# A change to a kernel

A Trainium2 kernel in raw Bass. Each change is traced through the code before it is run; then its result is given, and at the end why.

## The inputs

From the reference program:

~~~python
D_MODEL = 1024
BATCH = 1
SEQ = 1024
DEPTH = 2
DEC_BATCH = 8
DEC_SEQ = 4
PAST_LEN = 2048
PAGE_SIZE = 128
N_A_LAYERS = DEPTH // 2
N_B_LAYERS = DEPTH - N_A_LAYERS
SSM_GROUP = 16
SSM_GROUPS = D_MODEL // SSM_GROUP
SSM_STATE = 64
DT_MIN = 1e-3
DT_MAX = 1e-1
HEAD_DIM = 64
HEADS_PER_BRANCH = D_MODEL // HEAD_DIM
KV_HEADS_PER_BRANCH = 4
Q_PER_KV = HEADS_PER_BRANCH // KV_HEADS_PER_BRANCH
BRANCHES = ((128, 1), (512, 4), (2048, 16))
N_BRANCH = len(BRANCHES)
Q_WIDTH = N_BRANCH * HEADS_PER_BRANCH * HEAD_DIM
KV_WIDTH = N_BRANCH * 2 * KV_HEADS_PER_BRANCH * HEAD_DIM
ATTN_OUT = HEADS_PER_BRANCH * HEAD_DIM
D_FF = 4 * D_MODEL
ROPE_THETA = 10000.0
NORM_EPS = 1e-6
MAX_Q_BLOCK = 128
kernel_name = "yoco_s5_dilated_swa_decode_step"
~~~

The reference program's inputs, by name, type and shape:

~~~text
x_prompt: float32 [1, 1024, 1024]
x_sample: float32 [8, 4, 1024]
cache_kv_w128: float32 [8, 128, 2, 4, 64]
cache_kv_w512: float32 [8, 512, 2, 4, 64]
cache_kv_w2048: float32 [8, 2048, 2, 4, 64]
state_ssm_re: float32 [1, 8, 64, 64]
state_ssm_im: float32 [1, 8, 64, 64]
norm_mix: float32 [2, 1024]
norm_ffn: float32 [2, 1024]
ssm_a_re: float32 [1, 64, 64]
ssm_a_im: float32 [1, 64, 64]
ssm_log_dt: float32 [1, 64]
ssm_b_re: float32 [1, 64, 64, 16]
ssm_b_im: float32 [1, 64, 64, 16]
ssm_c_re: float32 [1, 64, 16, 64]
ssm_c_im: float32 [1, 64, 16, 64]
ssm_d: float32 [1, 1024]
w_glu: float32 [1, 1024, 2048]
kv_norm: float32 [1024]
w_kv: float32 [1024, 1536]
w_q: float32 [1, 1024, 3072]
w_o: float32 [1, 1024, 1024]
w_up: float32 [2, 1024, 4096]
w_down: float32 [2, 4096, 1024]
final_norm: float32 [1024]
~~~

## The kernel

This version passes the check below. Parts that the changes do not touch are left out, as marked.

~~~python
import concourse.bass as bass
from concourse import mybir
from contextlib import ExitStack
F32 = mybir.dt.float32
F32R = mybir.dt.float32r
ACT = mybir.ActivationFunctionType
ALU = mybir.AluOpType
AX = mybir.AxisListType
D = 1024
SEQ = 1024
NS, TS = 8, 4
NSMP = NS * TS
NT = SEQ + NSMP
KT = D // 128
TG, TW = 3, NT // 3
G, PST, GC = 64, 64, 16
NQ = G // 2
L = 8
NCH = SEQ // L
FF = 4 * D
HD = 64
NKV = 4
EPS = 1e-6
BR = ((128, 1), (512, 4), (2048, 16))
NTT = SEQ // 128
NEG = -1.0e30
H_AT = 0
RS_AT = H_AT + KT * NT * 4
TMP_AT = RS_AT + NT * 4
SMALL_AT = TMP_AT + 2 * NT * 4
# ... lines 31 to 33 left out
HIDL_AT = HIDH_AT + 4 * NT * 4
RAW_AT = HIDL_AT + 4 * NT * 4
# ... lines 36 to 38 left out
class Signals:
    def __init__(self, m, phase):
        self.m, self.phase = m, phase
    def __call__(self, name):
        sem = self.m.nc.alloc_semaphore(name=f"{self.phase}_{name}")
        self.m.used.append(sem)
        return sem
# ... lines 46 to 61 left out
        self.ps = ctx.enter_context(nc.psum_tensor("PS", [128, 8, 512], F32))
        self.h = self.at("H", [128, KT, NT], F32, H_AT)
        self.rs = self.at("RS", [128, NT], F32, RS_AT)
        self.tmp = self.at("TMP", [128, 2, NT], F32, TMP_AT)
        self.ident = self.at("IDENT", [128, 128], F32, SMALL_AT)
        self.ones = self.at("ONES", [128, 128], F32R, SMALL_AT + 512)
        self.gain = self.at("GAIN", [128, 7, KT], F32, SMALL_AT + 1024)
# ... lines 69 to 71 left out
        self.hidh = self.at("HIDH", [128, 4, NT], F32R, HIDH_AT)
        self.hidl = self.at("HIDL", [128, 4, NT], F32R, HIDL_AT)
        self.raw = self.at("RAW", [128, 2, 2048], F32, RAW_AT)
        self.wh = self.at("WH", [128, 2, 2048], F32R, WH_AT)
        self.wl = self.at("WL", [128, 2, 2048], F32R, WL_AT)
# ... lines 77 to 80 left out
    def at(self, name, shape, dt, offset):
        return self.nc.alloc_sbuf_tensor_at(name, shape, dt, offset=self.base + offset)
    def dram(self, name, shape):
        return self.nc.dram_tensor(name, shape, F32).ap()
class Ahead:
    def __init__(self, nc, m, sig, loads):
        self.nc, self.m, self.loads = nc, m, loads
        self.w_in, self.w_hi, self.w_lo = [sig("w_in0"), sig("w_in1")], sig("w_hi"), sig("w_lo")
        self.per_slot = 16 * len([s for s, _, _ in loads if s == 0])
    def load(self, sp, slot=None):
        for at, dst, src in self.loads:
            if slot is None or at == slot:
                sp.dma_start(dst, src).then_inc(self.w_in[at], 16)
    def hi(self, act, slot=None):
        for s in range(2) if slot is None else (slot,):
            act.wait_ge(self.w_in[s], self.per_slot)
            self.nc.scalar.activation(self.m.wh[:, s, :], self.m.raw[:, s, :], ACT.Copy).then_inc(self.w_hi, 1)
    def lo(self, dve, slot=None):
        for s in range(2) if slot is None else (slot,):
            dve.wait_ge(self.w_hi, s + 1)
            self.nc.vector.tensor_tensor(self.m.wl[:, s, :], self.m.raw[:, s, :], f32(self.m.wh[:, s, :]),
                                         ALU.subtract).then_inc(self.w_lo, 1)
G_MIX0, G_MIX1, G_FFN0, G_FFN1, G_KV, G_FIN, G_SKIP = range(7)
def f32(ap):
    return ap.bitcast(F32)
class Norm:
    def __init__(self, nc, m, gain, at, frees=0, sums=0):
# ... lines 108 to 110 left out
        self.x_free, self.x_hi, self.x_lo, self.squared, self.gathered, self.parts, self.summed, self.mean, self.final = m.norm_signals
        self.nc, self.m, self.gain, self.n = nc, m, gain, m.norms
        m.norms += 1
        self.at8, self.at7, self.at2, self.frees, self.sums = KT * self.n, (KT - 1) * self.n, 2 * self.n, frees, sums
        self.sq = m.at(f"SQ{self.n}", [128, 2, NT], F32, at)
        self.sqr = m.at(f"SQR{self.n}", [128, 2, NT], F32R, at)
    def hi(self, act, k):
        scale = 1.0 if self.gain is None else self.m.gain[:, self.gain, k:k + 1]
        self.nc.scalar.activation(self.m.xh[:, k, :], self.m.h[:, k, :], ACT.Copy, scale=scale).then_inc(self.x_hi, 1)
# ... lines 120 to 130 left out
    def square(self, act, k):
        if k >= 2:
            act.wait_ge(self.gathered, self.at7 + k - 1)
        self.nc.scalar.activation(self.sq[:, 0 if k else 1, :], self.m.h[:, k, :], ACT.Square).then_inc(self.squared, 1)
    def gather(self, dve, k):
        if k == 0:
            return
        dve.wait_ge(self.squared, self.at8 + k + 1)
        if k >= 2:
            dve.wait_ge(self.gathered, self.at7 + k - 1)
        self.nc.vector.tensor_tensor(self.sq[:, 1, :], self.sq[:, 1, :], self.sq[:, 0, :], ALU.add).then_inc(self.gathered, 1)
    def split_sum(self, dve):
        dve.wait_ge(self.gathered, self.at7 + KT - 1)
        self.nc.vector.tensor_copy(self.sqr[:, 0, :], self.sq[:, 1, :]).then_inc(self.parts, 1)
        dve.wait_ge(self.parts, self.at2 + 1)
        self.nc.vector.tensor_tensor(self.sqr[:, 1, :], self.sq[:, 1, :], f32(self.sqr[:, 0, :]), ALU.subtract).then_inc(self.parts, 1)
# ... lines 147 to 153 left out
def product(nc, m, bank, wh, wl, xh, xl, kn, sem, ready=None, freed=None, ts=range(TG)):
    for k in range(kn):
        if ready:
            ready(k)
        for t in ts:
            c = slice(t * TW, (t + 1) * TW)
            out = m.ps[:, bank + t, 0:TW]
            nc.tensor.matmul(out, wh(k), xh[:, k, c], start=(k == 0), stop=False)
            nc.tensor.matmul(out, wh(k), xl[:, k, c], start=False, stop=False)
        for t in ts:
            c = slice(t * TW, (t + 1) * TW)
            mm = nc.tensor.matmul(m.ps[:, bank + t, 0:TW], wl(k), xh[:, k, c], start=False, stop=(k == kn - 1))
# ... lines 166 to 169 left out
def banks(m, s):
    return m.ps[:, 3 * s:3 * s + 3, 0:TW]
def cols3(ap):
    return ap.rearrange("p (t c) -> p t c", t=TG)
def mlp_ahead(nc, m, phase, w_up):
    up_v = w_up.rearrange("(k p) n -> p k n", p=128)
    return Ahead(nc, m, Signals(m, phase), [(j, m.raw[:, j, :].rearrange("p (k n) -> p k n", k=KT),
                                             up_v[:, :, 256 * j:256 * j + 256]) for j in range(2)])
def mlp_phase(nc, m, block, phase, ahead, norm, free, w_up, w_down, tail):
    NC_ = FF // 512
    up_v = w_up.rearrange("(k p) n -> p k n", p=128)
    down_v = w_down.rearrange("(k p) n -> p k n", p=128)
    sig = Signals(m, phase)
    w_in, w_hi, w_lo, done = ahead.w_in, ahead.w_hi, ahead.w_lo, sig("done")
# ... lines 184 to 190 stand in the diff
            src = up_v[:, :, bass.ds(c * 512 + 256 * j, 256)]
            dst = raw.rearrange("p (k n) -> p k n", k=KT)
        else:
            src = down_v[:, bass.ds(c * 4, 4), 512 * (j - 2):512 * (j - 1)]
            dst = raw.rearrange("p (k n) -> p k n", k=4)
        sp.dma_start(dst, src).then_inc(w_in[j % 2], 16)
    def is_last(c):
        return isinstance(c, int) and c == NC_ - 1
    @block.sync
    def _(sp):
        def body(c):
            for j in range(4):
                if is_last(c) and j >= 2:
                    continue
                sp.wait_ge(w_lo, 4 * c + j + 1)
                load(sp, c + (j + 2) // 4, (j + 2) % 4)
        peeled(sp, NC_, body)
        tail.load(sp)
    @block.scalar
    def _(act):
        def split_hi(c, j):
            act.wait_ge(w_in[j % 2], 16 * (2 * c + j // 2) + 16)
            nc.scalar.activation(m.wh[:, j % 2, :], m.raw[:, j % 2, :], ACT.Copy).then_inc(w_hi, 1)
        def body(c):
            for j in range(4):
                if j < 2:
                    for i in (2 * j, 2 * j + 1):
                        act.wait_ge(done, 12 * c + i + 1)
                        if i or not isinstance(c, int) or c:
                            act.wait_ge(sq, 4 * c + i)
# ... lines 221 to 223 left out
                        nc.scalar.activation(m.hidh[:, i, :], m.tmp[:, 0, :], ACT.Square).then_inc(hid_hi, 1)
# ... lines 225 to 228 left out
                act.wait_ge(done, 12 * c + USED[j])
# ... lines 230 to 232 left out
    def _(dve):
        def split_lo(c, j):
            dve.wait_ge(w_hi, 4 * c + j + 1)
            nc.vector.tensor_tensor(m.wl[:, j % 2, :], m.raw[:, j % 2, :], f32(m.wh[:, j % 2, :]),
                                    ALU.subtract).then_inc(w_lo, 1)
        def mean(part):
            dve.wait_ge(norm.summed, norm.sums + part + 1)
            if part == 0:
                ins = nc.vector.tensor_scalar(m.rs[:, 0:SEQ].rearrange("p (b n) -> p b n", b=2), m.ps[:, 6:8, :], 1.0 / D, EPS,
                                              ALU.mult, ALU.add)
            else:
                ins = nc.vector.tensor_scalar(m.rs[:, SEQ:NT], m.ps[:, 6, 0:NSMP], 1.0 / D, EPS, ALU.mult, ALU.add)
            ins.then_inc(norm.mean, 1)
        norm.split_sum(dve)
        def body(c):
            first = isinstance(c, int) and c == 0
            for j in range(4):
                if j < 2:
                    for i in (2 * j, 2 * j + 1):
                        dve.wait_ge(relu, 4 * c + i + 1)
                        if i or not first:
                            dve.wait_ge(hid_lo, 4 * c + i)
                        nc.vector.tensor_tensor(m.tmp[:, 1, :], m.tmp[:, 0, :], m.tmp[:, 0, :],
                                                ALU.mult).then_inc(sq, 1)
                        dve.wait_ge(sq, 4 * c + i + 1)
                        dve.wait_ge(hid_hi, 4 * c + i + 1)
                        nc.vector.tensor_tensor(m.hidl[:, i, :], m.tmp[:, 1, :], f32(m.hidh[:, i, :]),
                                                ALU.subtract).then_inc(hid_lo, 1)
                        if first and i in (1, 2):
                            mean(i - 1)
                else:
                    for i in range(4):
                        f = 4 * (j - 2) + i
# ... lines 266 to 271 stand in the diff
                        else:
                            dve.wait_ge(added, 8 * c - 7 + f)
                        hv = cols3(m.h[:, f, :])
                        nc.vector.tensor_tensor(hv, banks(m, f % 2), hv, ALU.add).then_inc(added, 1)
                        if is_last(c):
                            tail.dve(dve, f)
                if is_last(c) and j >= 2:
                    continue
                split_lo(c + (j + 2) // 4, (j + 2) % 4)
            if first:
                nc.vector.reciprocal(m.rs[:], m.rs[:]).then_inc(inverse, 1)
        peeled(dve, NC_, body)
    @block.tensor
    def _(pe):
        def body(c):
            first = isinstance(c, int) and c == 0
            for j in range(4):
                pe.wait_ge(w_lo, 4 * c + j + 1)
                wh, wl = m.wh[:, j % 2, :], m.wl[:, j % 2, :]
                if j < 2:
                    for i in (2 * j, 2 * j + 1):
# ... lines 293 to 296 left out
                        else:
                            pe.wait_ge(added, 8 * c - 1 + i)
                        o = 128 * (i % 2)
                        product(nc, m, 3 * (i % 2), lambda k: wh[:, 256 * k + o:256 * k + o + 128],
                                lambda k: wl[:, 256 * k + o:256 * k + o + 128], m.xh, m.xl, KT, done,
                                (lambda k: norm.ready(pe, k)) if first and i == 0 else None)
                        if first and i == 1:
                            norm.sum_up(pe, [(m.ps[:, 6, :], 0), (m.ps[:, 7, :], 512)])
                        if first and i == 2:
                            pe.wait_ge(norm.mean, norm.sums + 1)
                            norm.sum_up(pe, [(m.ps[:, 6, 0:NSMP], SEQ)])
                else:
                    for i in range(4):
                        f = 4 * (j - 2) + i
                        if f < 2:
                            pe.wait_ge(relu, 4 * c + 3 + f)
# ... lines 313 to 318 stand in the diff
                            for t in range(TG):
                                q = slice(t * TW, (t + 1) * TW)
                                w = wh[:, 512 * k + o:512 * k + o + 128]
                                out = m.ps[:, 3 * (f % 2) + t, 0:TW]
                                nc.tensor.matmul(out, w, m.hidh[:, k, q], start=(k == 0), stop=False)
                                nc.tensor.matmul(out, w, m.hidl[:, k, q], start=False, stop=False)
                            for t in range(TG):
                                q = slice(t * TW, (t + 1) * TW)
                                mm = nc.tensor.matmul(m.ps[:, 3 * (f % 2) + t, 0:TW],
                                                      wl[:, 512 * k + o:512 * k + o + 128],
                                                      m.hidh[:, k, q], start=False, stop=(k == 3))
                        mm.then_inc(done, 1)
        peeled(pe, NC_, body)
def mix_blocks(w, b, gated):
    wv = w.rearrange("(k p) n -> p k n", p=128)
    if gated:
        return [(0, wv[:, :, bass.ds(b * 128 + D, 128)]), (128, wv[:, :, bass.ds(b * 128, 128)])]
    return [(0, wv[:, :, bass.ds(b * 256, 256)])]
def mix_ahead(nc, m, phase, w, gated):
    sig = Signals(m, phase)
# ... lines 339 to 341 left out
def mix_product_phase(nc, m, block, phase, w, gated, ahead, norm, w_next, before=None, ready=None):
    NB = KT if gated else KT // 2
    sig = Signals(m, phase)
    w_in, w_hi, w_lo = ahead.w_in, ahead.w_hi, ahead.w_lo
    done, added = sig("done"), sig("added")
# ... lines 347 to 363 left out
    def _(sp):
        def body(c):
            for s in range(2):
                sp.wait_ge(w_lo, 2 * c + s + 1)
# ... lines 368 to 373 left out
    def _(act):
        def split_hi(b2, s):
            act.wait_ge(w_in[s], per_load * b2 + per_load)
            nc.scalar.activation(m.wh[:, s, :], m.raw[:, s, :], ACT.Copy).then_inc(w_hi, 1)
        def body(c):
            for s in range(2):
                if gated:
                    act.wait_ge(done, 4 * c + 2 * s + 1)
# ... lines 382 to 384 left out
                if last(c) and s:
                    for k in range(KT):
                        if k < KT - 1:
                            act.wait_ge(norm.x_free, norm.frees + k + 1)
                        else:
                            act.wait_ge(done, 2 * NB)
                        act.wait_ge(added, k + 1)
# ... lines 392 to 395 left out
                else:
                    act.wait_ge(done, 4 * c + 2 * s + 2)
# ... lines 398 to 403 left out
    def _(dve):
        def split_lo(n, s):
            dve.wait_ge(w_hi, n + 1)
            nc.vector.tensor_tensor(m.wl[:, s, :], m.raw[:, s, :], f32(m.wh[:, s, :]),
                                    ALU.subtract).then_inc(w_lo, 1)
        def add_gated(c, s):
            dve.wait_ge(gate, 2 * c + s + 1)
            dve.wait_ge(done, 4 * c + 2 * s + 2)
            if s or not isinstance(c, int) or c:
                dve.wait_ge(added, 2 * c + s)
# ... lines 414 to 417 left out
            nc.vector.tensor_tensor(hv, hv, m.tmp[:, 1, :], ALU.add).then_inc(added, 1)
        def add(c, s, i):
            dve.wait_ge(done, 4 * c + 2 * s + i + 1)
            hv = m.h[:, bass.ds(4 * c + 2 * s + i, 1), :].rearrange("p a (t n) -> p (a t) n", t=TG)
            nc.vector.tensor_tensor(hv, banks(m, i), hv, ALU.add).then_inc(added, 1)
# ... lines 423 to 447 left out
    def _(pe):
        def body(c):
            first = isinstance(c, int) and c == 0
            for s in range(2):
                pe.wait_ge(w_lo, 2 * c + s + 1)
                wh, wl = m.wh[:, s, :], m.wl[:, s, :]
                for i in range(2):
                    if s or not first:
                        if not gated:
                            pe.wait_ge(added, 4 * c + 2 * s + i - 1)
# ... lines 458 to 504 left out
        at = m.at
# ... lines 506 to 565 left out
        sig = Signals(m, "s5")
# ... lines 567 to 573 left out
        self.squared, self.rs_step, self.root, self.u_rows, self.u_smp, self.u_zero, self.b_zero = (
            sig(n) for n in ("squared", "rs_step", "root", "u_rows", "u_smp", "u_zero", "b_zero"))
# ... lines 576 to 594 left out
def s5_phase(nc, m, block, s, f, a, outs, ahead):
    ps = m.ps
    S = lambda i: s.scr[:, i, :]
# ... lines 598 to 612 left out
    def _(sp):
        sp.dma_start(m.ident[:], a["c_ident"]).then_inc(f.ident_in, 16)
# ... lines 615 to 640 left out
    def _(pool):
# ... lines 642 to 653 left out
        step = Chain(pool, f.rs_step)
        for x in range(2):
            rs = s.rsq[:, :, set_of(x)]
# ... lines 657 to 661 left out
            pool.wait_ge(f.root, 2 * x + 2)
# ... lines 663 to 673 left out
        def load_x(u):
            t, half = unit(u)
            src = xp[:, t, :] if t < L else xs_rows
            pool.dma_start(s.xr_of(u)[0:h_rows(u), :], src[:, 512 * half:512 * half + 512]).then_inc(f.xr_in[u % 4], 16)
# ... lines 678 to 697 left out
    def _(act):
        def square(t):
# ... lines 700 to 704 left out
            nc.scalar.activation(s.junk[:, t % 2], s.xt[:, t, :], ACT.Square, accum_out=s.rsq[:, 0, TS + t:TS + t + 1]).then_inc(f.squared, 1)
        def root(x):
            act.wait_ge(f.rs_step, 5 * x + 1)
            rs = s.rsq[:, :, set_of(x)]
            nc.scalar.activation(rs[:, 1], rs[:, 0], ACT.Ln).then_inc(f.root, 1)
            act.wait_ge(f.root, 2 * x + 1)
            nc.scalar.activation(rs[:, 3], rs[:, 1], ACT.Exp, scale=-0.5).then_inc(f.root, 1)
        def scale_samples():
            act.wait_ge(f.rs_step, 5)
            us = s.urs[:, TS * GC:TS * GC + G * TS * GC].rearrange("n (g t c) -> n g t c", t=TS, c=GC)
            for t in range(TS):
                nc.scalar.activation(us[:, :, t, :], s.sxt[:, t, :].rearrange("p (g c) -> p g c", c=GC), ACT.Copy,
                                     scale=s.rsq[0:NS, 1, t:t + 1]).then_inc(f.u_smp, 1)
        def scale_rows(lo, n):
            for t in range(lo, lo + n):
                nc.scalar.activation(s.ur[:, :, t, :], s.xt[:, t, :].rearrange("p (g c) -> p g c", c=GC), ACT.Copy,
                                     scale=s.rsq[:, 1, TS + t:TS + t + 1]).then_inc(f.u_rows, 1)
# ... lines 722 to 743 left out
        nc.scalar.activation(S(3), S(2), ACT.Exp).then_inc(f.act_v, 1)
        act.wait_ge(f.step_v, 2)
        nc.scalar.activation(S(5), S(4), ACT.Exp).then_inc(f.act_v, 1)
        act.wait_ge(f.step_v, 9)
        nc.scalar.activation(S(8), S(7), ACT.Sin).then_inc(f.act_v, 1)
        nc.scalar.activation(S(9), S(7), ACT.Sin, scale=0.5).then_inc(f.act_v, 1)
# ... lines 750 to 755 left out
        for r, half in enumerate((slice(0, 64), slice(64, 128))):
            for i in range(2):
                src = ps[half, 2 + 2 * i:4 + 2 * i, :].rearrange("p b (q r c) -> p (b q) r c", r=2, c=GC)[:, :, r, :]
                nc.scalar.activation(s.cri[half, i], src, ACT.Copy, scale=-1.0 if i else 1.0).then_inc(f.c_kept, 1)
        act.wait_ge(f.h_t, 1)
        nc.scalar.activation(s.h0[:].rearrange("p i n q -> p (i n q)"), ps[:, 1, :], ACT.Copy)
        nc.scalar.activation(m.gain[:].rearrange("p a k -> p (a k)")[:, 0:48], ps[:, 7, 0:48], ACT.Copy).then_inc(f.c_kept, 1)
# ... lines 763 to 817 left out
        for k in range(KT + 1):
            if k == 6:
                ahead.hi(act, 1)
            if k < KT:
                for r in range(2):
                    if k in OWN_KEPT:
                        act.wait_ge(f.summed, 2 * (k - OWN_KEPT[0]) + r + 1)
                        src = y_view(k, r)
                    else:
                        act.wait_ge(f.y_done, k + 1)
                        src = ps[:, 2 * (k % 3) + r, :].rearrange("p (x t c) -> p x t c", x=4, c=GC)
# ... lines 829 to 834 left out
    def _(dve):
        step = Chain(dve, f.step_v)
# ... lines 837 to 858 left out
        src = S(6)
        for part in PI_PARTS:
            step(nc.vector.scalar_tensor_tensor(out=S(7), in0=S(10), scalar=-part, in1=src, op0=ALU.mult, op1=ALU.add))
            src = S(7)
# ... lines 863 to 964 left out
        after, tt = s.states(1), s.xtmp
# ... lines 966 to 988 left out
        def low(k):
            dve.wait_ge(f.x_hi, k + 1)
            nc.vector.tensor_tensor(m.xl[:, k, SEQ:NT], s.gs[:, k], f32(m.xh[:, k, SEQ:NT]), ALU.subtract)
            nc.vector.tensor_tensor(m.xl[:, k, 0:SEQ], bank4(6, 2), f32(m.xh[:, k, 0:SEQ]), ALU.subtract).then_inc(f.x_lo, 1)
# ... lines 993 to 1028 left out
    def _(pe):
# ... lines 1030 to 1034 left out
        tr(ps[0:32, 0, 96:128], s.dgr[:, 0, :], m.ident[0:NQ, 0:NQ]).then_inc(f.row_t, 1)
# ... lines 1036 to 1051 left out
        tr(ps[:, 7, 0:48], s.grows[:], m.ident[0:48, 0:48]).then_inc(f.h_t, 1)
# ... lines 1053 to 1172 left out
        for k in range(KT):
            for t in range(TS):
                for x in range(4):
                    rows = slice(32 * x, 32 * x + 32)
# ... lines 1177 to 1216 left out
        at = m.at
# ... lines 1218 to 1232 left out
        self.wh = at("AWH", [128, 2, KT, 128], F32R, RAW_AT + 8192)
        self.wl = at("AWL", [128, 2, KT, 128], F32R, RAW_AT + 16384)
# ... lines 1235 to 1304 left out
def kept_tiles(b):
    return [t for t in range(NTT) if b == 2 or (b == 1 and t % 2 == 1) or (b == 0 and t == 7)]
# ... lines 1307 to 1309 left out
class ColTiles:
    def __init__(self, nc, m, s, sig, a):
# ... lines 1312 to 1314 left out
        self.w_in, self.w_g, self.w_hi, self.w_lo = [sig("w_in0"), sig("w_in1")], sig("w_g"), sig("w_hi"), sig("w_lo")
# ... lines 1316 to 1323 left out
            lo = 1024 * b + 256 * g + 128 * (kind - 1)
            sp.dma_start(dst, self.wq[:, :, lo:lo + 128]).then_inc(self.w_in[c % 2], 16)
    def loaded(self, c):
        return sum(32 if i % 3 == 0 else 16 for i in range(c % 2, c + 1, 2))
    def scale(self, dve, c):
        gain = self.m.gain[:, G_KV if c % 3 == 0 else G_MIX1, :].unsqueeze(2).to_broadcast([128, KT, 128])
        dve.wait_ge(self.w_in[c % 2], self.loaded(c))
        self.nc.vector.tensor_tensor(self.s.raw[:, c % 2], self.s.raw[:, c % 2], gain, ALU.mult).then_inc(self.w_g, 1)
    def hi(self, act, c):
        act.wait_ge(self.w_g, c + 1)
        self.nc.scalar.activation(self.s.wh[:, c % 2], self.s.raw[:, c % 2], ACT.Copy).then_inc(self.w_hi, 1)
    def lo(self, dve, c):
        dve.wait_ge(self.w_hi, c + 1)
# ... lines 1337 to 1342 stand in the diff
        for c in range(2):
            sp.wait_ge(self.w_lo, 4 * (FF // 512) - 1)
            self.w.load(sp, c)
    def act(self, act, f):
        act.wait_ge(self.norm.final, f + 1)
        self.norm.hi(act, f)
        self.norm.square(act, f)
        if f == 3:
            act.wait_ge(self.w_lo, 4 * (FF // 512))
            self.w.hi(act, 0)
            self.w.hi(act, 1)
    def dve(self, dve, f):
        m = self.m
        dve.wait_ge(self.inverse, 1)
        dve.wait_ge(self.added, FF // 512 * KT - KT + f + 1)
        self.nc.vector.tensor_tensor(m.h[:, f, :], m.h[:, f, :], m.rs[:], ALU.mult).then_inc(self.norm.final, 1)
        if f:
            self.norm.gather(dve, f - 1)
        self.norm.lo(dve, f)
        if f == 1:
            self.w.scale(dve, 0)
            self.w.scale(dve, 1)
# ... lines 1365 to 1367 left out
        if f == KT - 1:
            self.norm.gather(dve, f)
class Mixing:
# ... lines 1371 to 1373 left out
        sig = Signals(m, "mi")
# ... lines 1375 to 1377 left out
        self.ex, self.exd, self.step, self.made, self.turned, self.kept = (sig(n) for n in ("ex", "exd", "step", "made", "turned", "kept"))
        self.weighed, self.added = sig("weighed"), sig("added")
        self.rows_in, self.row_hi, self.rows, self.sel_made = sig("rows_in"), sig("row_hi"), sig("rows"), sig("sel_made")
# ... lines 1381 to 1388 left out
    def load_maxima(self, eng, g, sem):
# ... lines 1390 to 1393 left out
        for r in range(8):
            src = s.mld[g].rearrange("(r i) b t c -> r b t i c", r=8)[r, 0]
            eng.dma_start(s.ml3[:, 0, r].rearrange("p x h -> p (x h)"), src).then_inc(sem, 16)
            src = s.mld[g].rearrange("(e i) b (q h) c -> e b q h i c", e=2, h=2)[r // 4, 1, r % 4]
            eng.dma_start(s.ml3[:, 1, r].rearrange("p x h -> p (x h)"), src).then_inc(sem, 16)
# ... lines 1399 to 1403 left out
    def pool_load(self, pool, w, b):
# ... lines 1405 to 1407 left out
        if b == 0 and w:
            pool.wait_ge(self.added, 2 * w)
        elif b == 1 and w:
            pool.wait_ge(self.x_out, 16 * w)
        elif b == 2:
            pool.wait_ge(self.added, 2 * w + 1)
# ... lines 1414 to 1417 left out
    def pool_store(self, pool, w):
        pool.wait_ge(self.added, 2 * w + 2)
# ... lines 1420 to 1428 left out
        step = Chain(dve, self.step, 6 * g)
# ... lines 1430 to 1434 left out
    def act_exp(self, act, g):
        act.wait_ge(self.ex, g + 1)
        self.nc.scalar.activation(self.s.cc[:, 4:7], self.s.cc[:, 1:4], ACT.Exp).then_inc(self.exd, 1)
# ... lines 1438 to 1440 left out
        step = Chain(dve, self.step, 6 * g + 2)
# ... lines 1442 to 1455 left out
    def act_keep(self, act, g, src):
        if g:
            act.wait_ge(self.ct_out, 16 * g)
        self.nc.scalar.activation(self.s.ct[:], src, ACT.Copy).then_inc(self.kept, 1)
# ... lines 1460 to 1464 left out
    def dve_add(self, dve, w, b):
        dve.wait_ge(self.weighed, 3 * w + b + 1)
        if b == 2:
            dve.wait_ge(self.added, 2 * w + 1)
        acc = self.s.cb[:, w % 2]
        self.nc.vector.tensor_tensor(acc, acc, self.s.cb[:, (w + 1) % 2], ALU.add).then_inc(self.added, 1)
# ... lines 1471 to 1476 left out
    def pool_rows(self, pool, g, free, count):
        pool.wait_ge(self.ct_out, 16 * (g + 1))
        pool.wait_ge(free, count)
        rows = self.s.cd[g].rearrange("(k r) i -> k (r i)", r=8)
        for e in range(2):
            for y, n in ((0, 12), (12, 12), (24, 8)):
                pool.dma_start(self.s.cr_raw[32 * e + y:32 * e + y + n, :], rows[0:n, 512 * e:512 * e + 512]).then_inc(self.rows_in, 16)
# ... lines 1484 to 1488 left out
    def dve_choice(self, dve):
        nc, s, ident = self.nc, self.s, self.m.ident
        for r in (slice(0, 32), slice(32, 64)):
            c = r.start
            nc.vector.tensor_tensor(s.sel1[r, :], ident[r, c:c + 12], ident[r, c + 12:c + 24], ALU.add).then_inc(self.sel_made, 1)
# ... lines 1494 to 1498 left out
    def dve_rows(self, dve, g):
# ... lines 1500 to 1503 left out
        self.nc.vector.scalar_tensor_tensor(out=s.cr[:], in0=f32(s.cr[:]), scalar=s.low_rows[:, 0:1], in1=s.cr_raw[:], op0=ALU.mult, op1=ALU.add).then_inc(self.rows, 1)
# ... lines 1505 to 1515 left out
    def pe_spread(self, pe, p):
        w, b = 4 + p // 3, p % 3
        pair = 2 * b + w % 2
        pe.wait_ge(self.rows, w // 2 - 1)
        for e in range(2):
            if p:
                pe.wait_ge(self.taken, 2 * p - 1 + e)
            rows = slice(32 * e, 32 * e + 24)
            self.nc.tensor.matmul(self.m.ps[:, self.BANKS[e], :], self.s.sel[rows, pair, :], self.s.cr[rows, :],
                                  start=True, stop=True).then_inc(self.spread, 1)
    def dve_piece(self, dve, p, free, n):
# ... lines 1527 to 1529 left out
        if b == 0:
            dve.wait_ge(free, n)
            if p == 0:
                dve.wait_ge(self.added, 8)
# ... lines 1534 to 1581 left out
class SampleKeys:
    def __init__(self, nc, m, s):
        sig = Signals(m, "sk")
# ... lines 1585 to 1601 left out
        ps = self.m.ps
# ... lines 1603 to 1617 left out
    def keep_act(self, act, c):
        act.wait_ge(self.turned, c + 1)
        dst, src = self.place(c)
        self.nc.scalar.activation(dst, src, ACT.Copy).then_inc(self.kept[0], 1)
    def keep_dve(self, dve, c):
        dve.wait_ge(self.turned, c + 1)
        dst, src = self.place(c)
        self.nc.vector.tensor_copy(dst, src).then_inc(self.kept[1], 1)
    def zero_queries(self, pool, b, zero):
        pool.dma_start(self.s.qbl[:, b], zero.to_broadcast([128, 2 * NSMP * 32])).then_inc(self.qb_zero, 16)
# ... lines 1628 to 1636 left out
def attention_phase(nc, m, block, s, a, outs, w, norm, mlp, mix, keys_s):
    ps = m.ps
# ... lines 1639 to 1649 left out
    sig = Signals(m, "at")
    root, rs_step, rope_made, turned_by = sig("root"), sig("rs_step"), sig("rope_made"), sig("turned_by")
# ... lines 1652 to 1661 left out
    def _(sp):
        for k in range(KT):
            if k == KT - 1:
                sp.wait_ge(mlp.done, FF // 512 * 12)
# ... lines 1666 to 1669 left out
        for c in range(36):
            if c + 2 < 36:
                sp.wait_ge(w.w_lo, c + 1)
# ... lines 1673 to 1740 left out
    def _(act):
# ... lines 1742 to 1798 left out
        act.wait_ge(norm.mean, norm.sums + 1)
        nc.scalar.activation(m.tmp[:, 1, :], m.tmp[:, 0, :], ACT.Ln).then_inc(root, 1)
        act.wait_ge(root, 1)
        nc.scalar.activation(s.rsv[:], m.tmp[:, 1, :], ACT.Exp, scale=-0.5).then_inc(root, 1)
# ... lines 1803 to 1822 left out
    def _(dve):
# ... lines 1824 to 1847 left out
        def rotate(c):
# ... lines 1849 to 1851 left out
            rows = slice(0, 64) if kind == 0 else slice(0, 128)
            if kind == 0:
# ... lines 1854 to 1860 left out
                nc.vector.tensor_tensor(by_tile(qb[64:128, 0:SEQ], b, 1), by_tile(qa[64:128, 0:SEQ], b, 0),
                                        by_tile(s.rsv[64:128, 0:SEQ], b, 0), ALU.mult).then_inc(v_moved, 1)
            dve.wait_ge(swapped[c % 2], swaps(c))
            nc.vector.tensor_tensor(qa[rows], qa[rows], s.rope[rows, 0], ALU.mult)
            nc.vector.tensor_tensor(qb[rows], qb[rows], s.rope[rows, 1], ALU.mult).then_inc(rotated, 1)
# ... lines 1866 to 1872 left out
            if kind:
                nc.vector.tensor_tensor(by_tile(s.qt[:, n % 2, kind - 1], b, 1), xa, xb, ALU.add)
                nc.vector.tensor_tensor(s.qs[:, b, 2 * g + kind - 1], qa[:, SEQ:NT], qb[:, SEQ:NT], ALU.add).then_inc(roped, 1)
            else:
# ... lines 1877 to 1880 left out
                nc.vector.tensor_tensor(s.kn[k0:k0 + 64, g // 2, b], qa[rows, SEQ:NT], qb[rows, SEQ:NT], ALU.add).then_inc(roped, 1)
# ... lines 1882 to 1895 left out
        def maxima(u):
# ... lines 1897 to 1902 left out
            for r in range(4):
                nc.vector.tensor_tensor_reduce(
                    out=s.ssb[:, u % 2, r, 0:k], in0=ps[:, 3 + r % 2, 256 * (r // 2):256 * (r // 2) + k], in1=mask,
                    scale=1.0, scalar=-3.0e38, op0=ALU.add, op1=ALU.max, accum_out=s.mx[:, u % 2, r:r + 1]).then_inc(ttr, 1)
# ... lines 1907 to 1916 left out
        dve.wait_ge(norm.summed, norm.sums + 1)
        nc.vector.tensor_scalar(cols3(m.tmp[:, 0, :]), banks(m, 1), 1.0 / D, EPS, ALU.mult, ALU.add).then_inc(norm.mean, 1)
# ... lines 1919 to 1940 left out
    def _(pe):
        def project(i):
# ... lines 1943 to 1946 left out
            elif i == 0:
                pe.wait_ge(mlp.added, FF // 512 * KT - 1)
# ... lines 1949 to 1961 left out
            else:
                c = 3 * n + ("kv", "q0", "q1").index(kind)
                x = j - (0, 3, 7)[c % 3]
                if x == 0:
                    pe.wait_ge(w.w_lo, c + 1)
                lo, z = CHUNKS[x]
                for k in range(KT):
                    if i == 0:
                        norm.ready(pe, k)
                    wh, wl = s.wh[:, c % 2, k], s.wl[:, c % 2, k]
# ... lines 1972 to 2036 left out
def sample_phase(nc, m, block, s, a, mix, wo, keys_s):
    ps = m.ps
    sig = Signals(m, "sm")
# ... lines 2040 to 2053 left out
    def _(sp):
# ... lines 2055 to 2092 left out
        for k in range(4):
            sp.dma_start(s.xf[:, k, 0:SEQ], s.xd[k]).then_inc(x_in, 16)
# ... lines 2095 to 2100 left out
    def _(pool):
        pool.wait_ge(s.maxed, N_STEPS)
        nc.gpsimd.memset(s.snt[:, 16 * NSMP:], 0.0).then_inc(new_zero, 1)
# ... lines 2104 to 2112 left out
    def _(act):
# ... lines 2114 to 2126 left out
        nc.scalar.activation(s.snt[:, 0:16 * NSMP], ps[0:96, 4, :], ACT.Copy).then_inc(new_kept, 1)
# ... lines 2128 to 2160 left out
        for k in range(KT):
# ... lines 2162 to 2165 left out
            nc.scalar.activation(m.xl[:, k, 0:SEQ], result(k), ACT.Copy).then_inc(x_hi, 1)
# ... lines 2167 to 2169 left out
        nc.scalar.activation(m.xl[:, :, SEQ:NT], s.at_s[:], ACT.Copy).then_inc(s_hi, 1)
        wo.hi(act, 1)
    @block.vector
    def _(dve):
        dve.wait_ge(s.scores, N_STEPS)
        dve.wait_ge(s.pv, N_STEPS)
        def place(u):
            g, t = u // 4, u % 4
            dve.wait_ge(picked, u + 1)
            for e in range(2):
                src = ps[64 * e:64 * e + 64, 6:8, :].rearrange("p b c -> p (b c)")[:, 256:528].rearrange("p (j c) -> p j c", j=2)
                src = src[:, :, 0:128].rearrange("p j (n h r) -> p r j n h", n=4, r=2)[:, :, :, :, 2 * e:2 * e + 2]
# ... lines 2182 to 2185 left out
        def low(k):
            dve.wait_ge(x_hi, k + 1)
            nc.vector.tensor_tensor(m.xh[:, k, 0:SEQ], result(k), f32(m.xl[:, k, 0:SEQ]), ALU.subtract).then_inc(x_lo, 1)
# ... lines 2189 to 2197 left out
        def norm_p(u):
            dve.wait_ge(expd, u + 1)
            nc.vector.reciprocal(s.sst[:, 3, u:u + 1], s.sst[:, 2, u:u + 1]).then_inc(rec, 1)
# ... lines 2201 to 2242 left out
        nc.vector.tensor_tensor(m.xh[:, :, SEQ:NT], s.at_s[:], f32(m.xl[:, :, SEQ:NT]), ALU.subtract).then_inc(s_lo, 1)
        wo.lo(dve, 1)
    @block.tensor
    def _(pe):
# ... lines 2247 to 2285 left out
        def turn_p(u):
# ... lines 2287 to 2291 left out
            nc.tensor.transpose(ps[0:96, 5, 384:512], s.spr[:, u % 2, 384:480], m.ident[:]).then_inc(p_turned, 1)
# ... lines 2293 to 2320 left out
            pe.wait_ge(kept_p, u + 1)
            nc.tensor.matmul(out, s.spt[0:96, u % 2, 3, :], s.vn[:], start=True, stop=False)
            for b, j in enumerate((0, 1 + t, 5 + t)):
                for n in range(4):
                    mm = nc.tensor.matmul(out[32 * n:32 * n + 32], s.spt[:, u % 2, b, 32 * n:32 * n + 32],
                                          tile(u, n, j, 256, 256), start=False, stop=(b == 2))
            mm.then_inc(pv, 1)
    def choose_last(pe):
        pe.wait_ge(placed, 7)
        pe.wait_ge(kept_o, 8)
        for j in range(2):
            mm = nc.tensor.transpose(ps[:, 6, 256 + 128 * j:384 + 128 * j], s.osb[:, 1, 128 * j:128 * j + 128], m.ident[:])
        mm.then_inc(picked, 1)
# ... lines 2334 to 2356 stand in the diff
    rows_made, turned, kept0, kept1, root, f_step, y_out = (sig(n) for n in (
        "rows_made", "turned", "kept0", "kept1", "root", "f_step", "y_out"))
    yr = m.at("YR", [128, 9, D], F32, XL_AT)
    fs = m.at("FS", [128, 6, 9], F32, SMALL_AT + 1312)
    F = lambda i: fs[:, i, :]
    def rows(t):
        return 128 if t < NTT else NSMP
    @block.tensor
    def _(pe):
        def columns(bank, src, vec):
# ... lines 2367 to 2397 stand in the diff
            nc.scalar.activation(yr[0:n, t, 0:512], ps[0:n, 2 * (t % 3), :], ACT.Copy, scale=fs[0:n, 5, t:t + 1]).then_inc(kept0, 1)
    @block.vector
    def _(dve):
# ... lines 2401 to 2416 stand in the diff
            nc.vector.tensor_scalar(yr[0:n, t, 512:1024], ps[0:n, 1 + 2 * (t % 3), :], fs[0:n, 5, t:t + 1], None,
                                    ALU.mult).then_inc(kept1, 1)
    @block.sync
    def _(sp):
        for t in range(9):
            n = rows(t)
            sp.wait_ge(kept0, t + 1)
            sp.wait_ge(kept1, t + 1)
            dst = outs[0][0].rearrange("(p t) d -> t p d", p=128)[t] if t < NTT else outs[1].rearrange("n t d -> (n t) d")
            sp.dma_start(dst, yr[0:n, t, :]).then_inc(y_out, 16)
        sp.wait_ge(y_out, 16 * 9)
def program(nc, a, outs):
    with ExitStack() as ctx:
        m = Mem(nc, ctx)
        s5, at = S5Mem(m), AttnMem(m)
# ... lines 2432 to 2436 left out
        with nc.Block() as block:
            n0, n1 = Norm(nc, m, G_FFN0, TOP_AT), Norm(nc, m, None, TMP_AT, sums=2)
            n2, n3 = Norm(nc, m, G_FFN1, TOP_AT, frees=KT - 1, sums=3), Norm(nc, m, None, TMP_AT)
# ... lines 2440 to 2442 left out
            w, mix = ColTiles(nc, m, at, Signals(m, "at"), a), Mixing(nc, m, at)
# ... lines 2444 to 2494 left out
~~~

## The check

Each version is built for the chip and then run in the instruction-level simulator with its race detector on. The run must end, and the outputs must be finite and agree with the reference within bounds. A version can fail by a data race, a semaphore race, a deadlock, NaN or inf, wrong values, a read of memory that it has not written, or a refusal by the build. The simulator fills memory that was never written with NaN and refuses most reads of bytes that still belong to an earlier tile.

## Change 1, to the kernel above

~~~diff
--- before.py
+++ after.py
@@ -184,7 +184,8 @@
     relu, sq, hid_hi, hid_lo, added = sig("relu"), sig("sq"), sig("hid_hi"), sig("hid_lo"), sig("added")
     lifted, inverse = sig("lifted"), sig("inverse")
     USED = (2, 4, 8, 12)
-    tail.done, tail.added, tail.w_lo, tail.inverse = done, added, w_lo, inverse
+    thirds = sig("thirds") if tail.by_thirds else None
+    tail.done, tail.added, tail.w_lo, tail.inverse, tail.thirds = done, added, w_lo, inverse, thirds
     def load(sp, c, j):
         raw = m.raw[:, j % 2, :]
         if j < 2:
@@ -266,6 +267,9 @@
                         if first:
                             dve.wait_ge(norm.mean, norm.sums + 2)
                             nc.vector.tensor_tensor(m.h[:, f, :], m.h[:, f, :], m.rs[:], ALU.mult).then_inc(lifted, 1)
+                        if tail.by_thirds and is_last(c) and f == KT - 1:
+                            tail.last_dve(dve, added, 8 * c - 7 + f)
+                            continue
                         dve.wait_ge(done, 12 * c + 4 + f + 1)
                         if first:
                             dve.wait_ge(lifted, f + 1)
@@ -313,6 +317,16 @@
                         else:
                             pe.wait_ge(added, 8 * c + f - 1)
                         o = 128 * i
+                        if tail.by_thirds and is_last(c) and f == KT - 1:
+                            for t in range(TG):
+                                q, out = slice(t * TW, (t + 1) * TW), m.ps[:, 3 * (f % 2) + t, 0:TW]
+                                for k in range(4):
+                                    at = slice(512 * k + o, 512 * k + o + 128)
+                                    nc.tensor.matmul(out, wh[:, at], m.hidh[:, k, q], start=(k == 0), stop=False)
+                                    nc.tensor.matmul(out, wh[:, at], m.hidl[:, k, q], start=False, stop=False)
+                                    mm = nc.tensor.matmul(out, wl[:, at], m.hidh[:, k, q], start=False, stop=(k == 3))
+                                mm.then_inc(thirds, 1)
+                            continue
                         for k in range(4):
                             if f == 0:
                                 pe.wait_ge(hid_lo, 4 * c + k + 1)
@@ -1337,6 +1351,7 @@
         self.nc.vector.tensor_tensor(self.s.wl[:, c % 2], self.s.raw[:, c % 2], f32(self.s.wh[:, c % 2]),
                                      ALU.subtract).then_inc(self.w_lo, 1)
 class AttnTail:
+    by_thirds = False
     def __init__(self, nc, m, w, norm):
         self.nc, self.m, self.w, self.norm = nc, m, w, norm
     def load(self, sp):
@@ -2334,23 +2349,49 @@
     s.choose_last, s.kept_groups = choose_last, [(keys_s.kept[x], keys_s.before(max(c for c in keys_s.of(7) if keys_s.by_dve(c) == x)))
                                                  for x in range(2)]
 class FinalTail:
+    by_thirds = True
     def __init__(self, nc, m, norm):
         self.nc, self.m, self.norm = nc, m, norm
         self.yf = m.at("YF", [128, KT, NT], F32, XH_AT)
-        self.gained = Signals(m, "fin")("gained")
+        self.sq7 = m.at("SQ7", [128, NT], F32, RAW_AT)
+        self.zero = m.at("ZERO", [1, 128], F32, SMALL_AT + 1536)
+        sig = Signals(m, "fin")
+        self.gained, self.third_in, self.third_sq, self.zeroed = sig("gained"), sig("third_in"), sig("third_sq"), sig("zeroed")
     def load(self, sp):
         pass
     def act(self, act, f):
+        if f == KT - 1:
+            act.wait_ge(self.w_lo, FF // 128)
+            for t in range(TG):
+                c = slice(t * TW, (t + 1) * TW)
+                act.wait_ge(self.third_in, t + 1)
+                self.nc.scalar.activation(self.sq7[:, c], self.m.h[:, f, c], ACT.Square).then_inc(self.third_sq, 1)
+            return
         act.wait_ge(self.added, FF // 512 * KT - KT + f + 1)
         self.norm.square(act, f)
     def dve(self, dve, f):
         dve.wait_ge(self.added, FF // 512 * KT - KT + f + 1)
+        if f:
+            self.norm.gather(dve, f - 1)
+        else:
+            self.nc.vector.memset(self.zero[:], 0.0).then_inc(self.zeroed, 1)
         self.nc.vector.tensor_scalar(self.yf[:, f, :], self.m.h[:, f, :], self.m.gain[:, G_FIN, f:f + 1], None,
                                      ALU.mult).then_inc(self.gained, 1)
-        if f:
-            self.norm.gather(dve, f - 1)
-        if f == KT - 1:
-            self.norm.gather(dve, f)
+    def last_dve(self, dve, added, count):
+        f = KT - 1
+        dve.wait_ge(added, count)
+        for t in range(TG):
+            c = slice(t * TW, (t + 1) * TW)
+            dve.wait_ge(self.thirds, t + 1)
+            h = self.m.h[:, f, c]
+            self.nc.vector.tensor_tensor(h, self.m.ps[:, 3 * (f % 2) + t, 0:TW], h, ALU.add).then_inc(self.third_in, 1)
+            if t == 0:
+                self.norm.gather(dve, f - 1)
+        for t in range(TG):
+            c = slice(t * TW, (t + 1) * TW)
+            dve.wait_ge(self.third_in, t + 1)
+            self.nc.vector.tensor_scalar(self.yf[:, f, c], self.m.h[:, f, c], self.m.gain[:, G_FIN, f:f + 1], None,
+                                         ALU.mult).then_inc(self.gained, 1)
 def final_phase(nc, m, block, outs, tail):
     ps, norm, yf = m.ps, tail.norm, tail.yf
     sig = Signals(m, "fin")
@@ -2367,31 +2408,41 @@
             for t in range(NTT):
                 nc.tensor.matmul(ps[:, bank, t:t + 1], src[:, 128 * t:128 * t + 128], vec, start=True, stop=True)
             nc.tensor.matmul(ps[:, bank, 8:9], src[:, NT - 128:NT], vec, start=True, stop=True)
-            mm = nc.tensor.matmul(ps[0:NSMP, bank, 8:9], src[:, SEQ:NT], vec, start=True, stop=True)
-            mm.then_inc(rows_made, 1)
+            return nc.tensor.matmul(ps[0:NSMP, bank, 8:9], src[:, SEQ:NT], vec, start=True, stop=True)
+        def open_columns(bank, src, vec):
+            nc.tensor.matmul(ps[:, bank, 0:9], tail.zero[:], tail.zero[:, 0:9], start=True, stop=False)
+            for t in range(9):
+                more_columns(bank, src, vec, t)
+        def more_columns(bank, src, vec, t, stop=False):
+            n = rows(t)
+            return nc.tensor.matmul(ps[0:n, bank, t:t + 1], src[:, 128 * t:128 * t + n], vec, start=False, stop=stop)
         def turn(t):
             n, b = rows(t), 2 * (t % 3)
             for k in range(KT):
                 mm = nc.tensor.transpose(ps[0:n, b + k // 4, 128 * (k % 4):128 * (k % 4) + 128], yf[:, k, 128 * t:128 * t + n], m.ident[:])
             mm.then_inc(turned, 1)
         pe.wait_ge(tail.inverse, 1)
-        columns(7, m.rs, m.ident[:, 0:1])
-        pe.wait_ge(tail.gained, KT)
+        columns(7, m.rs, m.ident[:, 0:1]).then_inc(rows_made, 1)
+        pe.wait_ge(tail.zeroed, 1)
+        pe.wait_ge(norm.gathered, norm.at7 + KT - 2)
+        open_columns(6, norm.sq[:, 1], f32(m.ones[:, 0:1]))
+        for t in (0, 1, 2, 3, 4, 5, 6, 8, 7):
+            if t in (0, 2, 5):
+                pe.wait_ge(tail.third_sq, (0, 2, 5).index(t) + 1)
+            mm = more_columns(6, tail.sq7, f32(m.ones[:, 0:1]), t, t == NTT - 1)
+        mm.then_inc(rows_made, 1)
+        pe.wait_ge(tail.gained, KT + TG - 1)
         for t in range(3):
             turn(t)
-        pe.wait_ge(norm.gathered, norm.at7 + KT - 1)
-        columns(6, norm.sq[:, 1], f32(m.ones[:, 0:1]))
         for t in range(3, 9):
             pe.wait_ge(kept0, t - 2)
             pe.wait_ge(kept1, t - 2)
             turn(t)
     @block.scalar
     def _(act):
-        act.wait_ge(f_step, 4)
-        nc.scalar.activation(F(2), F(1), ACT.Ln).then_inc(root, 1)
-        act.wait_ge(root, 1)
-        nc.scalar.activation(F(3), F(2), ACT.Exp, scale=-0.5).then_inc(root, 1)
-        act.wait_ge(f_step, 9)
+        act.wait_ge(f_step, 5)
+        nc.scalar.activation(F(2), F(1), ACT.Sqrt).then_inc(root, 1)
+        act.wait_ge(f_step, 10)
         for t in range(9):
             n = rows(t)
             act.wait_ge(turned, t + 1)
@@ -2401,16 +2452,17 @@
         step = Chain(dve, f_step)
         dve.wait_ge(rows_made, 1)
         step(nc.vector.tensor_copy(F(0), ps[:, 7, 0:9]))
+        step(nc.vector.tensor_tensor(F(4), F(0), F(0), ALU.mult))
+        step(nc.vector.tensor_scalar(F(4), F(4), 1.0 / D, None, ALU.mult))
         dve.wait_ge(rows_made, 2)
-        step(nc.vector.tensor_tensor(F(1), ps[:, 6, 0:9], F(0), ALU.mult))
-        step(nc.vector.tensor_tensor(F(1), F(1), F(0), ALU.mult))
-        step(nc.vector.tensor_scalar(F(1), F(1), 1.0 / D, EPS, ALU.mult, ALU.add))
-        dve.wait_ge(root, 2)
+        step(nc.vector.tensor_tensor(F(1), ps[:, 6, 0:9], F(4), ALU.mult))
+        step(nc.vector.tensor_scalar(F(1), F(1), EPS, None, ALU.add))
+        dve.wait_ge(root, 1)
+        step(nc.vector.reciprocal(F(3), F(2)))
         step(nc.vector.tensor_tensor(F(4), F(3), F(3), ALU.mult))
-        step(nc.vector.tensor_tensor(F(4), F(4), F(1), ALU.mult))
-        step(nc.vector.tensor_scalar(F(4), F(4), -0.5, 1.5, ALU.mult, ALU.add))
-        step(nc.vector.tensor_tensor(F(3), F(3), F(4), ALU.mult))
-        step(nc.vector.tensor_tensor(F(5), F(3), F(0), ALU.mult))
+        step(nc.vector.scalar_tensor_tensor(out=F(4), in0=F(4), scalar=-0.5, in1=F(1), op0=ALU.mult, op1=ALU.mult))
+        step(nc.vector.scalar_tensor_tensor(out=F(4), in0=F(4), scalar=1.5, in1=F(3), op0=ALU.add, op1=ALU.mult))
+        step(nc.vector.tensor_tensor(F(5), F(4), F(0), ALU.mult))
         for t in range(9):
             n = rows(t)
             dve.wait_ge(turned, t + 1)
~~~

### Trace

1. The hunks, in order.
- `mlp_phase` head: new semaphore `thirds`, only for a tail with `by_thirds`.
- MLP DVE body: at c=7, f=7 the add goes to `last_dve`; the `done` wait and the `added` increment of that trip are skipped.
- MLP PE body: at c=7, f=7 the matmuls run third by third into banks 3, 4, 5, signalling `thirds` instead of `done`.
- `AttnTail.by_thirds = False`.
- `FinalTail`: new `SQ7` [128, 1056] at `RAW_AT`, `ZERO` [1, 128] at `SMALL_AT + 1536`, signals `third_in`, `third_sq`, `zeroed`; gather moved before the gain multiply.
- `final_phase` PE: bank 6 becomes one accumulation group, issued before the turns.
- Final ACT and DVE: Sqrt replaces Ln and Exp; new chain on `FS`.

2. PE thirds. f=7 gives j=3, i=3, o=384, banks 3·1+t. The kept wait is `added >= 8c+f-1` = 62, the add of f=5, which was the last reader of banks 3 to 5. Each third has its own bank with `start=(k == 0)`. The skipped `hid_lo` wait applies to f=0 only. `done` now ends at 95 in this phase. ACT's `act.wait_ge(done, 12 * c + USED[j])` would need 96 at c=7, j=3; the lines around it (225 to 228) are left out. SP and DVE both skip that trip with `is_last(c) and j >= 2`. `mlp.done >= 96` in the attention phase belongs to the MLP with `AttnTail`, whose counts are unchanged.

3. `last_dve`. The count is 8·7−7+7 = 56, the add of (c=6, f=7), the last writer of `h[:, 7]`. Third t waits `thirds >= t+1` and reads bank 3+t while PE writes bank 4+t, a different bank. The gain multiply waits `third_in >= t+1`. `added` ends at 63. ACT's wait for f≤6 is 57+f, at most 63, and is met.

4. Norm counts. n3 has at8=24, at7=21. `square(k)` waits `gathered >= 20+k` for k≥2. `dve(f)` issues gather(f−1), so gather(1) to gather(5) come from f=2 to 6, and gather(6) from `last_dve` at t=0. Gather(6) waits `squared >= 31`, which square(6) gives after `added >= 63` and `gathered >= 26`. Both are raised earlier in DVE's stream, so no cycle forms. `gathered` ends at 27, and PE waits at7+KT−2 = 27. The counts match. The totals fall one short of a full norm; `FinalTail` serves the final norm, and line 2439 gives n3 as the last one built.

5. `SQ7` over `RAW`. It spans 4224 bytes per partition, inside slot 0 (8192 bytes). `w_lo` ends at 2+7·4+2 = 32, and `FF // 128` = 32, so ACT waits for the last `split_lo`, the last reader of raw. That instruction waited on `w_hi`, which waited on the load, so the DMA write and ACT's earlier read are ordered too. Each Square waits `third_in >= t+1`. The final tail loads nothing into raw.

6. `ZERO` placement. `GAIN` covers 1024 to 1248. `FS` is 6·9·4 = 216 bytes from 1312, ending at 1528. `ZERO` covers 1536 to 2048 on partition 0. The size of the small region (lines 31 to 33) and the tensors of lines 69 to 71 are left out, so an overlap with a live tensor cannot be shown. The memset runs at f=0 and PE waits `zeroed >= 1` before reading it under the same name.

7. Opening matmul. `tail.zero[:]` is a [1, 128] stationary operand and `zero[:, 0:9]` a [1, 9] moving operand, both fp32 at partition 0; the output is [128, 9] in bank 6. The Trainium skill, "PSUM — Partial Sum Buffer", states that a first matmul clears the written-bits of its bank on the quadrants it writes and sets them for its own columns. All 128 partitions of columns 0 to 8 therefore hold zero with bits set, and the `start=False` matmuls add. Column 8 receives sums on partitions 0 to 31 only; the others stay 0, giving F(1) = EPS there, which is finite. Bank 6's previous reader, `mean(1)`, precedes `inverse` on DVE, and PE waits `tail.inverse >= 1`.

8. Could the K=1 matmul and the K=128 matmuls after it collide in bank 6? The same page warns that writes from different row tiles of one tiling mode into one bank collide. The opening matmul starts at row 0, and the following ones span the full array from row 0, so these are not two distinct row tiles. The Trainium skill, "TensorE: Matmul & The Clock Gate", states that matmuls start and end in program order, so the zeros land first and one increment on the last matmul covers the group.

9. `third_sq` against column ranges. TW = 352. Tiles 0 and 1 end at column 256, within third 0. Tile 2 covers 256 to 384 and waits for 2; tile 4 ends at 640, below 704. Tile 5 covers 640 to 768 and waits for 3; tiles 6, 8 and 7 follow. Every read is covered. `stop=True` sits on t=7, the last issued, a full 128-partition write. `norm.sq[:, 1]` holds k=0 to 6 and `sq7` adds k=7, so the sum is complete.

10. Turns. `gained` reaches 7+3 = 10 = KT+TG−1. Turns 0 to 2 write banks 0 to 5. The last DVE reads of banks 3 to 5 signal `third_in`, which the last three gain multiplies wait on, so `gained >= 10` orders them. Banks 0 to 2 were read by the add of f=6, covered by `added >= 63` in `dve(6)`. Turns never touch banks 6 or 7, which DVE reads after `rows_made` 1 and 2. The late write of `yf[:, 7]` over XH follows `thirds`, long after the up-projection reads.

11. Final chain. The steps are copy (1), F0² (2), times 1/D (3), F1 (4), plus EPS (5), reciprocal (6), square (7), two fused steps (8, 9), F5 (10). ACT waits 5 and 10, as counted. F(4) is rewritten at step 7 after its read at step 4, through the chain, whose class is left out. The values are y = 1/sqrt(F1), F4 = −0.5·y²·F1, then (F4+1.5)·y, one Newton step, then times F0. F1 = S·F0²/D + EPS as before. ACT reads F(1) while DVE only reads it; `root >= 1` guards F(2). F1 is at least EPS, so Sqrt is defined.

12. DVE neighbours. The moved gather writes `sq[:, 1]`, the memset writes `ZERO`, and the multiply writes `yf[:, f]`; they share no bytes.

13. Weighing. No printed line shows a fault. The open points are ACT's `done` wait at 96, the bytes at `SMALL_AT + 1536`, and whether a group mixing 128- and 32-partition outputs is accepted. The riskiest new access is the Square into `SQ7` over raw slot 0, closed by `act.wait_ge(self.w_lo, FF // 128)`. The version is expected to pass.

Verdict before the run: it passes the check (chance of passing: 66 in 100).

### Result

The version passed the check. It also gave the right result on a Trainium2 chip.

## Why change 1 passed

A near version read memory that it had not written, or went out of bounds:

~~~text
RuntimeError: Attempt to read data for sbuf tensor SUMS_2548 (id: 141) accessed memory that's potentially conflicting with
  - IDENT_52 (line 82, 
~~~

From that version to this one:

~~~diff
--- before.py
+++ after.py
@@ -2355,7 +2355,7 @@
         self.yf = m.at("YF", [128, KT, NT], F32, XH_AT)
         self.sq7 = m.at("SQ7", [128, NT], F32, RAW_AT)
-        self.sums = m.at("SUMS", [128, SEQ + 128], F32, TMP_AT + NT * 4)
+        self.zero = m.at("ZERO", [1, 128], F32, SMALL_AT + 1536)
         sig = Signals(m, "fin")
-        self.gained, self.third_in, self.third_sq = sig("gained"), sig("third_in"), sig("third_sq")
+        self.gained, self.third_in, self.third_sq, self.zeroed = sig("gained"), sig("third_in"), sig("third_sq"), sig("zeroed")
     def load(self, sp):
         pass
@@ -2374,4 +2374,6 @@
         if f:
             self.norm.gather(dve, f - 1)
+        else:
+            self.nc.vector.memset(self.zero[:], 0.0).then_inc(self.zeroed, 1)
         self.nc.vector.tensor_scalar(self.yf[:, f, :], self.m.h[:, f, :], self.m.gain[:, G_FIN, f:f + 1], None,
                                      ALU.mult).then_inc(self.gained, 1)
@@ -2409,9 +2411,10 @@
             return nc.tensor.matmul(ps[0:NSMP, bank, 8:9], src[:, SEQ:NT], vec, start=True, stop=True)
         def open_columns(bank, src, vec):
-            for t in (8, *range(NTT)):
-                nc.tensor.matmul(ps[:, bank, t:t + 1], src[:, 128 * t:128 * t + 128], vec, start=(t == 8), stop=False)
-        def more_columns(bank, src, vec, t):
+            nc.tensor.matmul(ps[:, bank, 0:9], tail.zero[:], tail.zero[:, 0:9], start=True, stop=False)
+            for t in range(9):
+                more_columns(bank, src, vec, t)
+        def more_columns(bank, src, vec, t, stop=False):
             n = rows(t)
-            return nc.tensor.matmul(ps[0:n, bank, t:t + 1], src[:, 128 * t:128 * t + n], vec, start=False, stop=(t == NTT - 1))
+            return nc.tensor.matmul(ps[0:n, bank, t:t + 1], src[:, 128 * t:128 * t + n], vec, start=False, stop=stop)
         def turn(t):
             n, b = rows(t), 2 * (t % 3)
@@ -2421,10 +2424,11 @@
         pe.wait_ge(tail.inverse, 1)
         columns(7, m.rs, m.ident[:, 0:1]).then_inc(rows_made, 1)
+        pe.wait_ge(tail.zeroed, 1)
         pe.wait_ge(norm.gathered, norm.at7 + KT - 2)
-        open_columns(6, tail.sums, f32(m.ones[:, 0:1]))
+        open_columns(6, norm.sq[:, 1], f32(m.ones[:, 0:1]))
         for t in (0, 1, 2, 3, 4, 5, 6, 8, 7):
             if t in (0, 2, 5):
                 pe.wait_ge(tail.third_sq, (0, 2, 5).index(t) + 1)
-            mm = more_columns(6, tail.sq7, f32(m.ones[:, 0:1]), t)
+            mm = more_columns(6, tail.sq7, f32(m.ones[:, 0:1]), t, t == NTT - 1)
         mm.then_inc(rows_made, 1)
         pe.wait_ge(tail.gained, KT + TG - 1)
~~~

The weakest spot was the first read that opens the accumulation group in bank 6. The near version read the sums through a second name, `SUMS` [128, SEQ + 128] at `TMP_AT + NT * 4`: 1152 columns, 4608 bytes. `TMP` ends at `SMALL_AT`, 4224 bytes past that offset, so the last 96 columns (384 bytes) lay on `IDENT`. Its `open_columns` read `src[:, 128 * t:128 * t + 128]` with t = 8 first, columns 1024 to 1152, which fits the message naming `SUMS_2548` against `IDENT_52`. The rule comes from the message: a matmul's read of bytes belonging to another tensor is refused.

Here the sums are read as `norm.sq[:, 1]`, the name that `gather` writes, and `n = rows(t)` gives 32 at t = 8, so the read ends at column 1056 = NT. The full-height opening that the wide read supplied now comes from the matmul on `tail.zero` with `start=True`, after `pe.wait_ge(tail.zeroed, 1)`. By the Trainium skill, "PSUM — Partial Sum Buffer", a first matmul clears the bank's written-bits on its quadrants and sets them on its own columns. Columns 0 to 8 therefore hold zero on all 128 partitions, and the `start=False` matmuls add. Partitions 32 to 127 of column 8 stay zero, so the read of `ps[:, 6, 0:9]` is finite.

The trace in hindsight. Step 7 decided it: the zero matmul opens all nine columns on 128 partitions, and column 8 takes sums on partitions 0 to 31. The trace did not set down that `rows(8)` ends the read of `norm.sq[:, 1]` at column 1056, the bound the near version broke.

Steps 2 (ACT's `done` wait at 96), 4 (n3 as the tail's norm), 6 (the bytes at `SMALL_AT + 1536`) and 11 (`Chain`) rested on left-out lines. Step 8 argued the K=1 opening from tile position without a rule for it. The pass settles the three doubts of step 13, and the chip run gave the right result with that opening.

To carry over. When a PSUM group is opened by a read wider than the data, add offset and extent in bytes against the next tensor; when it is opened through a new name laid over an existing buffer, the bytes still belong to the tensor that wrote them, so read them under that name. For the last, partial tile, check that the slice stops at the written width (here `NT`) and that the `start=True` matmul covers every partition later read.
